# A change to a kernel

A Trainium2 kernel in Tile for eight cores. Each change is traced through the code before it is run; then its result is given, and at the end why.

## The inputs

From the reference program:

~~~python
D_MODEL = 1024
BATCH = 1
SEQ = 1024
DEPTH = 2
CHUNK = 64
HEAD_DIM = 64
A_Q_HEADS = 6
A_KV_HEADS = 2
A_GROUP = A_Q_HEADS // A_KV_HEADS
WINDOW = 128
A_PREV_CHUNKS = WINDOW // CHUNK - 1
A_BAND = (A_PREV_CHUNKS + 1) * CHUNK
B_HEADS = 6
B_QK_DIM = 32
B_V_DIM = 2 * B_QK_DIM
Q_BLOCK = 128
POOL_WINDOWS = (2, 4, 8, 16)
C_GROUPS = len(POOL_WINDOWS)
C_GROUP_DIM = 64
A_WIDTH = A_Q_HEADS * HEAD_DIM
B_WIDTH = B_HEADS * B_V_DIM
C_WIDTH = C_GROUPS * C_GROUP_DIM
MIX_WIDTH = A_WIDTH + B_WIDTH + C_WIDTH
IN_SPLITS = (A_Q_HEADS * HEAD_DIM, A_KV_HEADS * HEAD_DIM, A_KV_HEADS * HEAD_DIM,
             B_HEADS * 2 * B_QK_DIM, B_HEADS * 2 * B_QK_DIM, B_WIDTH, C_WIDTH)
IN_WIDTH = sum(IN_SPLITS)
IN_OFFSETS = tuple(int(v) for v in np.cumsum(IN_SPLITS)[:-1])
N_REL_BUCKETS = 32
REL_MAX_DISTANCE = 128
N_ATTN_HEADS = A_Q_HEADS + B_HEADS
D_FF = 2816
CONV_WIDTH = 3
LN_EPS = 1e-5
SUBLN_EPS = 1e-5
NEG_INF = -1e30
ALPHA = (2 * DEPTH) ** 0.25
def setup_float32(seed: int = 0) -> dict:
    key = jax.random.key(0)
    ks = jax.random.split(key, 24)
    f32 = jnp.float32
    nrm = lambda k, shape, sc: jax.random.normal(k, shape, f32) * sc
    return {
        'x': nrm(ks[0], (BATCH, SEQ, D_MODEL), 1.0),
        'w_in': nrm(ks[1], (DEPTH, D_MODEL, IN_WIDTH), D_MODEL ** -0.5),
        'a_sink': nrm(ks[2], (DEPTH, A_Q_HEADS), 0.5),
        'lam_q1': nrm(ks[3], (DEPTH, B_QK_DIM), 0.1),
        'lam_k1': nrm(ks[4], (DEPTH, B_QK_DIM), 0.1),
        'lam_q2': nrm(ks[5], (DEPTH, B_QK_DIM), 0.1),
        'lam_k2': nrm(ks[6], (DEPTH, B_QK_DIM), 0.1),
        'b_subln_g': 1.0 + nrm(ks[7], (DEPTH, B_V_DIM), 0.02),
        'c_pool_w': nrm(ks[8], (DEPTH, C_GROUPS, C_GROUP_DIM, C_GROUP_DIM), C_GROUP_DIM ** -0.5),
        'c_scale': 1.0 + nrm(ks[9], (DEPTH, C_WIDTH), 0.1),
        'w_o': nrm(ks[10], (DEPTH, MIX_WIDTH, D_MODEL), BETA * MIX_WIDTH ** -0.5),
        'ln1_g': 1.0 + nrm(ks[11], (DEPTH, D_MODEL), 0.02),
        'ln1_b': nrm(ks[12], (DEPTH, D_MODEL), 0.02),
        'w_up': nrm(ks[13], (DEPTH, D_MODEL, 2 * D_FF), D_MODEL ** -0.5),
        'conv_w': nrm(ks[14], (DEPTH, CONV_WIDTH, 2 * D_FF), CONV_WIDTH ** -0.5),
        'conv_b': nrm(ks[15], (DEPTH, 2 * D_FF), 0.02),
        'w_down': nrm(ks[16], (DEPTH, D_FF, D_MODEL), BETA * D_FF ** -0.5),
        'ln2_g': 1.0 + nrm(ks[17], (DEPTH, D_MODEL), 0.02),
        'ln2_b': nrm(ks[18], (DEPTH, D_MODEL), 0.02),
        'rel_bias': nrm(ks[19], (N_REL_BUCKETS, N_ATTN_HEADS), 0.5),
    }
def setup_float32(seed=0):
    import zlib
    import numpy as np
    out = dict(_drawn_inputs(seed))
    spreads = {}
    factors = {'a_sink': 8.0,
     'lam_q1': 8.0,
     'lam_k1': 3.223,
     'lam_q2': 3.785,
     'lam_k2': 3.257,
     'b_subln_g': 8.0,
     'conv_b': 6.463}
    for name, (base, spread) in spreads.items():
        noise = np.random.default_rng([zlib.crc32(name.encode()), seed]).standard_normal(out[name].shape)
        drawn = base * np.exp(spread * noise) if base else spread * noise
        out[name] = jnp.asarray(drawn.astype(out[name].dtype))
    for name, factor in factors.items():
        out[name] = (out[name] * factor).astype(out[name].dtype)
    return out
def setup_inputs():
    return {k: jnp.asarray(v).astype(jnp.bfloat16) for k, v in setup_float32(0).items()}
~~~

## The kernel

This version passes the check below. Parts that the changes do not touch are left out, as marked.

~~~python
import math
from contextlib import ExitStack
import numpy as np
import concourse.bass as bass
from concourse import mybir
from concourse.kernels.custom_comms.operand import DstId, remote_transfer
from concourse.libnrt import PhysicalAddress, get_dma_mask_from_physical, logical_to_physical_core_id
BF = mybir.dt.bfloat16
F32 = mybir.dt.float32
AF = mybir.ActivationFunctionType
ALU = mybir.AluOpType
AX = mybir.AxisListType
NP_BF = mybir.dt.np(BF) if hasattr(mybir.dt, "np") else None
ENG = {mybir.EngineType.PE, mybir.EngineType.Activation, mybir.EngineType.DVE, mybir.EngineType.Pool,
       mybir.EngineType.SP}
GROUP = [list(range(8))]
NEG = -1e30
ALPHA = 4.0 ** 0.25
FT = [(0, 128), (128, 128), (256, 96)]
def input_shard_spec():
    c = ("core_a", "core_b", "hbm")
    return {"w_down": (None, c, None)}
def _bucket(rel):
    n = np.abs(rel)
    large = 8 + (np.log(np.maximum(n, 1).astype(np.float32) / np.float32(8))
                 / np.float32(math.log(16)) * np.float32(8)).astype(np.int32)
    large = np.minimum(large, 15)
    return np.where(rel > 0, 16, 0) + np.where(n < 8, n, large)
# ... lines 29 to 51 left out
def kernel(tc, ins, outs):
# ... lines 53 to 60 left out
    with (
# ... lines 62 to 67 left out
        tc.tile_pool(name="dram", bufs=1, space=bass.MemoryType.DRAM) as dp,
        tc.manual_schedule(engines=ENG),
    ):
        def bank(b, nb=1, dt=F32):
            n = 512 * nb * (1 if dt == F32 else 2)
            return pp.tile([128, n], dt, name=f"b{b}", tag=f"b{b}_{nb}_{dt}", offset=2048 * b)
        class Coll:
            def __init__(self, outs_, sems):
                self.st, self.outs, self.got = ExitStack(), outs_, set()
                self.cc = self.st.enter_context(tc.collective(replica_groups=GROUP, shared_outs=outs_, sems=sems))
            def send(self, i, src, **kw):
                self.cc.remote_dma_broadcast_einops(self.outs[i], src, remote_sem=self.cc.sems[i], **kw)
            def acquire(self, i):
                if i in self.got:
                    return
                self.got.add(i)
                self.cc.wait_inc(self.cc.sems[i], 16, acquire=[self.outs[i]])
            def close(self):
                for i in range(len(self.outs)):
                    if i not in self.got:
                        self.acquire(i)
                self.st.close()
        def open_kv():
            halall = ap.tile([128, 8, 256], BF, name="halall")
            halc = ap.tile([128, 8, 64], BF, name="halc")
            kvf = ap.tile([128, 6144], BF, name="kvall", tag="xa")
            k0 = kvf[:, 0:1024].rearrange("p (r f) -> p r f", r=8)
            k12 = kvf[:, 1024:3072].rearrange("p (r f) -> p r f", r=8)
            va = kvf[:, 3072:6144].rearrange("p (r f) -> p r f", r=8)
            return (halall, halc, (k0, k12[:, :, 0:128], k12[:, :, 128:256]), va,
                    Coll([k0, va, halc[:], halall[:], k12], 5))
        kvs = open_kv()
        rb = cp.tile([32, 12], BF, name="rb")
        nc.scalar.dma_start(out=rb[:], in_=ins["rel_bias"][:, :])
        oh = cp.tile([32, 384], BF, name="oh")
        nc.scalar.dma_start(out=oh[:], in_=d_id[0:32, 256:640])
        ids = cp.tile([128, 704], BF, name="ids")
# ... lines 105 to 107 left out
        x_sb = ap.tile([128, 1024], BF, name="x_sb", tag="mixT")
        WG = ((1024, 1408), (640, 1024), (1408, 1792), (1792, 2048), (384, 640), (0, 384))
        def load_win(l, groups=WG, w=None):
            if w is None:
                w = wp.tile([128, 8, 2048], BF, name="w_in", tag="w_in")
            src = ins["w_in"][l].rearrange("(k p) n -> p k n", p=128)
            for a, b in groups:
                nc.sync.dma_start(out=w[:, :, a:b], in_=src[:, :, a:b])
            return w
# ... lines 117 to 119 left out
        flag = cp.tile([128, 3], F32, name="flag")
        sq_ = nc.gpsimd
        rb15 = cp.tile([128, 12], BF, name="rb15")
        warmj = cp.tile([128, 512], BF, name="junk")
# ... lines 124 to 126 left out
        misc = cp.tile([128, 256], F32, name="misc")
        sink = cp.tile([128, 2, 6], BF, name="sink")
        lams = cp.tile([128, 4, 2, 32], BF, name="lams")
        rows = cp.tile([70, 128], BF, name="rows")
        cvr = cp.tile([8, 704], BF, name="cvr")
        wbd = cp.tile([128, 2, 2, 128], BF, name="wbd")
        nc.vector.memset(wbd[:].rearrange("p a b c -> p (a b c)").bitcast(F32), 0.0)
        def load_lams():
            nc.gpsimd.dma_start(out=misc[:], in_=d_misc[bass.ds(notfirst, 1), :, :].rearrange("o p f -> p (o f)"))
        def load_lam():
            for i, n in enumerate(("lam_q1", "lam_k1", "lam_q2", "lam_k2")):
                nc.sync.dma_start(out=lams[:, i], in_=ins[n][:, :].unsqueeze(0).to_broadcast([128, 2, 32]))
        def load_rows():
            for i in range(2):
                nc.sync.dma_start(out=wbd[64 * i:64 * i + 64, :, :, 64 * i:64 * i + 64].rearrange("p l t d -> p (l t) d"),
                              in_=ins["c_pool_w"][:, :, :, :].rearrange("l (t g) c d -> g c (l t) d", g=2)[i])
            nc.sync.dma_start(out=sink[:], in_=ins["a_sink"][:, :].unsqueeze(0).to_broadcast([128, 2, 6]))
        def load_vec():
            nc.gpsimd.dma_start(out=rows[64:68, :], in_=ins["c_scale"][:, :].rearrange("l (k p) -> (l k) p", p=128))
            nc.gpsimd.dma_start(out=rows[68:70, 0:64], in_=ins["b_subln_g"][:, :])
            nc.gpsimd.dma_start(out=rows[68:70, 64:128], in_=ins["b_subln_g"][:, :])
            for i, n in enumerate(("ln1_g", "ln1_b", "ln2_g", "ln2_b")):
                nc.gpsimd.dma_start(out=rows[16 * i:16 * i + 16, :], in_=ins[n][:, :].rearrange("l (k p) -> (l k) p", p=128))
        gB = cp.tile([128, 1024], BF, name="gB")
        bB = cp.tile([128, 1024], BF, name="bB")
        def load_late():
            for gu in range(2):
                off = pid * 352 + 2816 * gu
                nc.sync.dma_start(out=cvr[0:6, 352 * gu:352 * gu + 352],
                                  in_=ins["conv_w"][:, :, :].rearrange("l i n -> (l i) n")[:, bass.ds(off, 352)])
                nc.sync.dma_start(out=cvr[6:8, 352 * gu:352 * gu + 352], in_=ins["conv_b"][:, bass.ds(off, 352)])
            nc.sync.dma_start(out=gB[:], in_=ins["ln2_g"][1:2, :].to_broadcast([128, 1024]))
            nc.sync.dma_start(out=bB[:], in_=ins["ln2_b"][1:2, :].to_broadcast([128, 1024]))
        def gate(dst, after):
            nc.gpsimd.tensor_copy(dst, after)
        def load_wo(l, after):
            wo = wp.tile([128, 8, 1024], BF, name="w_o", tag="w_o")
            gate(wo[:, 0, 0:1], after)
            nc.sync.dma_start(out=wo[:], in_=ins["w_o"][l].rearrange("(k p) n -> p k n", p=128))
            return wo
        def load_wu(l):
            wu = wp.tile([128, 8, 704], BF, name="w_up", tag="w_up")
            src = ins["w_up"][l].rearrange("(k p) n -> p k n", p=128)
            for gu in range(2):
                nc.sync.dma_start(out=wu[:, :, 352 * gu:352 * gu + 352],
                                  in_=src[:, :, bass.ds(pid * 352 + 2816 * gu, 352)])
            return wu
        def load_wd(l, after):
            wd = wp.tile([128, 3, 1024], BF, name="w_dn", tag="w_dn")
            gate(wd[:, 0, 0:1], after)
            nc.sync.dma_start(out=wd[:, 0:2, :], in_=ins["w_down"][l, 0:256, :].rearrange("(k p) n -> p k n", p=128))
            nc.sync.dma_start(out=wd[0:96, 2, :], in_=ins["w_down"][l, 256:352, :])
            return wd
        w_o, w_u, w_d = {}, {}, {}
        mhalf = cp.tile([128, 8], F32, name="mhalf")
        nc.vector.memset(mhalf[:], -0.5)
        junk = warmj
        mone = cp.tile([128, 2], F32, name="mone")
        nc.vector.memset(mone[:], -1.0)
        tiny = cp.tile([128, 2], F32, name="tiny")
        nc.vector.memset(tiny[:], 0.0)
        qbp = cp.tile([128, 6, 2, 2, 64], BF, name="qbp")
        nc.vector.memset(qbp[:].rearrange("p a b c d -> p (a b c d)").bitcast(F32), 0.0)
        akx = cp.tile([128, 2, 2, 384], BF, name="akx")
        nc.vector.memset(akx[:].rearrange("p a b c -> p (a b c)").bitcast(F32), 0.0)
        twl = cp.tile([128, 2, 64], BF, name="twl")
        lamc = cp.tile([128, 2], F32, name="lamc")
        nc.vector.memset(lamc[:], 1.0)
        def warm(n, b=7):
            p = bank(b)
            for _ in range(n):
                nc.tensor.matmul(p[:], junk[:, 0:128], junk[:], start=True, stop=True)
        def table(f):
            nc.scalar.activation(tiny[:, 1:2], tiny[:, 0:1], f)
        def transpose_in(src, evac, b0):
            for j in range(4):
                p = bank(b0[j], 1, BF)
                for k in (2 * j, 2 * j + 1):
                    nc.tensor.transpose(p[:, (k - 2 * j) * 128:(k - 2 * j + 1) * 128], src[k // 4][:, k % 4 * 128:(k % 4 + 1) * 128], ident)
                evac(p, j)
# ... lines 207 to 211 left out
        lsb = cp.tile([12, 384], BF, name="lsb")
        nc.vector.tensor_copy(lsb[:], p[0:12, 0:384])
        ldr = dp.tile([12, 384], BF, name="ldr")
        nc.sync.dma_start(out=ldr[:], in_=lsb[:])
        load_win(0, WG[1:3], w_in[0])
        near = ap.tile([64, 12, 192], BF, name="near", tag="actT")
        lap = ldr[:]
        def load_near(h0, c0):
            nc.sync.dma_start(out=near[:, h0:h0 + 6, c0:192],
                              in_=bass.AP(lap.tensor, lap.offset + 64 + c0 + h0 * 384, [[1, 64], [384, 6], [1, 192 - c0]]))
        load_near(6, 0)
        xT = ap.tile([128, 8, 128], BF, name="xT", tag="xT", bufs=2)
        def ev0(p, j):
            dst = xT[:, 2 * j:2 * j + 2, :].rearrange("p k s -> p (k s)")
            (nc.scalar.copy if j % 2 else nc.vector.tensor_copy)(dst, p[:, 0:256])
        transpose_in((x_sb[:, 0:512], x_sb[:, 512:1024]), ev0, (0, 1, 2, 3))
        warm(4)
        biasA = cp.tile([128, 6, 132], BF, name="biasA")
        biasB = cp.tile([128, 6, 1024], BF, name="biasB")
        tmpl = ap.tile([128, 2048], BF, name="tmpl", tag="xb")
# ... lines 232 to 235 left out
        rbf = cp.tile([128, 6], F32, name="rbf")
        nc.vector.tensor_copy(rbf[:], rb15[:, 6:12])
        def bias_far():
            for h in range(6):
                nc.vector.tensor_scalar_add(biasB[:, h, :], tmpl[:, bass.ds((7 - pid) * 64, 1024)], rbf[:, h:h + 1])
        def bias_a_mm(g):
            n = 4 - 2 * g
            p = bank(4 + 2 * g)
            nc.tensor.matmul(p[:, 0:128 * n], anti, near[:, 4 * g:4 * g + n, 64:192], start=True, stop=True)
            return p[:, 0:128 * n].rearrange("p (a b) -> p a b", a=n)
        def bias_a_ev(g, p):
            hh = slice(4 * g, 6 if g else 4)
            cp_ = nc.vector.tensor_copy if g else nc.scalar.copy
            cp_(biasA[64:128, hh, 0:128], p[64:128])
            cp_(biasA[0:64, hh, 0:64], p[0:64, :, 64:128])
            if g:
                nc.vector.tensor_scalar_add(biasA[0:64, hh, 64:128], p[0:64, :, 0:64], flag[0:64, 2:3])
            else:
                nc.scalar.activation(biasA[0:64, hh, 64:128], p[0:64, :, 0:64], AF.Identity, bias=flag[0:64, 2:3])
        def bias_b_mm(g):
            p = bank((4, 5, 7)[g])
            nc.tensor.matmul(p[:, 0:384], anti, near[:, 6 + 2 * g:8 + 2 * g, :], start=True, stop=True)
            return p
        def bias_b_ev(g, p):
            nc.vector.tensor_copy(biasB[:, 2 * g:2 * g + 2, bass.ds(pid * 64 + 384, 192)],
                                  p[:, 0:384].rearrange("p (a b) -> p a b", a=2))
        vec = cp.tile([128, 70], F32, name="vec")
        lam_init = [0.8 - 0.6 * math.exp(-0.3 * l) for l in range(2)]
        def vec_params():
            p = bank(6, 1, BF)
            nc.tensor.transpose(p[:, 0:70], rows[:, :], ident[0:70, 0:70])
            nc.vector.tensor_copy(vec[:], p[:, 0:70])
            nc.vector.tensor_scalar_mul(vec[:, 64:68], vec[:, 64:68], 1.0 / ALPHA)
            for l in range(2):
                nc.vector.tensor_scalar_mul(vec[:, 68 + l:69 + l], vec[:, 68 + l:69 + l],
                                            8.0 * (1.0 - lam_init[l]) / ALPHA)
        cv = cp.tile([128, 2, 3, 8], F32, name="cv")
        def conv_params():
            p = bank(6, 1, BF)
            for gu in range(2):
                for t, (o, n) in enumerate(FT):
                    i = gu * 3 + t
                    nc.tensor.transpose(p[0:n, i * 8:i * 8 + 8], cvr[:, 352 * gu + o:352 * gu + o + n], ident[0:8, 0:8])
            pv = p[:, 0:48].rearrange("p (g t c) -> p g t c", g=2, t=3)
            nc.vector.tensor_copy(cv[:, :, 0:2, :], pv[:, :, 0:2, :])
            nc.vector.tensor_copy(cv[0:96, :, 2, :], pv[0:96, :, 2, :])
        lt = cp.tile([128, 2, 2, 32], F32, name="lt")
        ls = cp.tile([128, 2, 2], F32, name="ls")
        neglam = cp.tile([128, 2], F32, name="neglam")
        def lam_params():
            for i in range(2):
                nc.vector.tensor_tensor(out=lt[:, i], in0=lams[:, 2 * i], in1=lams[:, 2 * i + 1], op=ALU.mult)
            nc.vector.tensor_reduce(out=ls[:], in_=lt[:], axis=AX.X, op=ALU.add)
            nc.scalar.activation(ls[:], ls[:], AF.Exp)
            nc.gpsimd.tensor_tensor(out=neglam[:], in0=ls[:, 1], in1=ls[:, 0], op=ALU.subtract)
            for l in range(2):
                nc.gpsimd.tensor_scalar_add(lamc[64:128, l:l + 1], neglam[64:128, l:l + 1], -lam_init[l])
                nc.gpsimd.tensor_scalar_mul(twl[:, l, :], two, lamc[:, l:l + 1])
        def stats(z):
            st = sm.tile([128, 3, 6], F32, name="st")
            mv = sm.tile([128, 2], F32, name="mv")
            for i, (t, c0, w_) in enumerate(z):
                nc.vector.bn_stats(out=st[:, i, :], in_=t[:, 0:w_])
            nc.vector.bn_aggr(out=mv[:], in_=st[:, 0:len(z), :].rearrange("p a b -> p (a b)"))
            return mv
        def layer_norm(z):
            mv = stats(z)
            rs = sm.tile([128, 2], F32, name="rsd")
            nc.vector.tensor_scalar_add(rs[:, 0:1], mv[:, 1:2], 1e-5 / ALPHA ** 2)
            nc.gpsimd.tensor_tensor(out=rs[:, 0:1], in0=rs[:, 0:1], in1=mhalf[:, 0:1], op=ALU.pow)
            nc.vector.scalar_tensor_tensor(out=rs[:, 1:2], in0=mv[:, 0:1], scalar=-1.0, in1=rs[:, 0:1],
                                           op0=ALU.mult, op1=ALU.mult)
            return mv, rs
        def normed(z, rs, dt):
            n = [wk.tile([128, 512], dt, name=f"nrm{h}", tag=f"nrm{h}", bufs=1) for h in range(2)]
            for i, (t, c0, w_) in enumerate(z):
                dst = n[c0 // 512][:, c0 % 512:c0 % 512 + w_]
                if i == 0:
                    nc.scalar.activation(dst, t[:, 0:w_], AF.Identity, bias=rs[:, 1:2], scale=rs[:, 0:1])
                else:
                    nc.vector.tensor_scalar(dst, t[:, 0:w_], rs[:, 0:1], rs[:, 1:2], op0=ALU.mult, op1=ALU.add)
            return n
        def ln_T(z, gcol, bcol, warmup, bs):
            mv, rs = layer_norm(z)
            warm(warmup)
            n = normed(z, rs, BF)
            xt = ap.tile([128, 8, 128], BF, name="xT", tag="xT", bufs=2)
            where = {0: (0, 0), 1: (1, 0), 2: (0, 1), 3: (1, 1), 4: (2, 0), 5: (3, 0), 6: (3, 1), 7: (3, 2)}
            ps = [bank(b, 1, BF) for b in bs]
            at = [ps[b][:, o * 128:o * 128 + 128] for b, o in where.values()]
            for k in range(8):
                nc.tensor.transpose(at[k], n[k // 4][:, k % 4 * 128:k % 4 * 128 + 128], ident)
            for k in range(8):
                g, b = vec[:, gcol + k:gcol + k + 1], vec[:, bcol + k:bcol + k + 1]
                if where[k][0] % 2:
                    nc.vector.tensor_scalar(xt[:, k, :], at[k], g, b, op0=ALU.mult, op1=ALU.add)
                else:
                    nc.scalar.activation(xt[:, k, :], at[k], AF.Identity, bias=b, scale=g)
            return xt
        def residual(z, xt):
            for t, c0, w_ in z:
                for k in range(c0 // 128, (c0 + w_) // 128):
                    nc.tensor.matmul(t[:, k * 128 - c0:k * 128 - c0 + 128], xt[:, k, :], ident, start=(k * 128 == c0), stop=False,
                                     skip_group_check=True)
        for l in range(2):
            w = w_in[l]
            hal = ap.tile([128, 256], BF, name="hal")
            hcs_ = ap.tile([128, 64], BF, name="halcs")
            kst = ap.tile([128, 384], BF, name="kst")
            vst = ap.tile([128, 384], BF, name="vst")
            cx = wk.tile([128, 2, 2, 80], F32, name="cx")
            vpx = ap.tile([128, 2, 128], BF, name="vpx")
            qa = ap.tile([128, 3, 128], BF, name="qa")
            vtmp = wk.tile([128, 128], BF, name="vtmp")
            halall, halc, kT, va, cc = kvs
            P = {}
            def projT(dst, cols):
                for k in range(8):
                    nc.tensor.matmul(dst, cols(k), xT[:, k, :], start=(k == 0), stop=(k == 7))
            def projR(dst, a, b):
                for k in range(8):
                    nc.tensor.matmul(dst, xT[:, k, :], w[:, k, a:b], start=(k == 0), stop=(k == 7))
            def projs(p, c0, js):
                for i, j in enumerate(js):
                    projT(p[:, i * 128:(i + 1) * 128], lambda k: w[:, k, c0 + 128 * j:c0 + 128 + 128 * j])
            def k_proj(js, b, send):
                p, n, c0 = bank(b), 128 * len(js), 128 * js[0]
                projs(p, 1024, js)
                nc.scalar.copy(kst[:, c0:c0 + n], p[:, 0:n])
                cc.send(send, kst[:, c0:c0 + n], repeat="R p f -> S p R f")
            qn = ap.tile([128, 3, 128], BF, name="qn")
            def q_proj(js, b):
                p, n = bank(b), 128 * len(js)
                jj = slice(js[0], js[-1] + 1)
                projs(p, 640, js)
                nc.scalar.mul(qn[:, jj].rearrange("p a b -> p (a b)"), p[:, 0:n], 32.0 ** -0.5)
                for b in range(4):
                    e = nc.vector.tensor_copy if b % 2 else nc.scalar.copy
                    e(qbp[32 * b:32 * b + 32].rearrange("p (j h) s m q -> p j h s m q", h=2)[:, jj, b // 2, :, b % 2, :],
                      qn[32 * b:32 * b + 32, jj].rearrange("p j (s q) -> p j s q", s=2))
            def v_proj():
                p = bank(2)
                projR(p[:, 0:384], 1408, 1792)
                P["v"] = p
            def v_ev():
                nc.scalar.copy(vst[:], P["v"][:, 0:384])
                cc.send(1, vst[:], repeat="R p f -> S p R f")
            def kva_mm(b=7):
                p = P["kva"] = bank(b)
                projT(p[:, 0:128], lambda k: w[:, k, 384:512])
                projR(p[:, 128:256], 512, 640)
            def kva_ev():
                nc.vector.tensor_copy(hal[:], P["kva"][:, 0:256])
                cc.send(3, hal[:], repeat="R p f -> S p R f")
                for g in range(2):
                    for e in range(2):
                        nc.gpsimd.tensor_copy(akx[64 * e:64 * e + 64, g, e, :].rearrange("p (s k) -> p s k", s=2)[:, :, 0:64],
                                              hal[64 * g:64 * g + 64, 0:128].rearrange("p (s k) -> p s k", s=2))
                nc.gpsimd.tensor_copy(vpx[0:64, 0, :], hal[0:64, 128:256])
                nc.gpsimd.tensor_copy(vpx[64:128, 1, :], hal[64:128, 128:256])
            def c_half(j, b=7):
                if j == 0:
                    P["c"] = bank(b)[:, 256:512] if l == 1 else bank(b)
                projT(P["c"][:, j * 128:(j + 1) * 128], lambda k: w[:, k, 1792 + 128 * j:1920 + 128 * j])
            def c_ev_():
                pv = P["c"][:, 0:256].rearrange("p (t s k) -> p t s k", t=2, s=2)
                nc.vector.tensor_copy(hcs_[:].rearrange("p (s t k) -> p t s k", s=2, t=2), pv[:, :, :, 48:64])
                nc.scalar.copy(cx[:, :, :, 16:80], pv)
                cc.send(2, hcs_[:], repeat="R p f -> S p R f")
            def qa_mm(j):
                if j == 0:
                    P["qa"] = bank(7)
                projT(P["qa"][:, j * 128:(j + 1) * 128], lambda k: w[:, k, 128 * j:128 + 128 * j])
            def qa_ev():
                nc.vector.tensor_scalar_mul(qa[:].rearrange("p a b -> p (a b)"), P["qa"][:, 0:384], 0.125)
            hflat = halall[:].rearrange("p r f -> p (r f)")
            hcflat = halc[:].rearrange("p r f -> p (r f)")
            def halo():
                nc.gpsimd.tensor_copy(biasA[:, :, 128], sink[:, l, :])
                cc.acquire(3)
                cc.close()
                for g in range(2):
                    for e in range(2):
                        src = hflat[64 * g:64 * g + 64]
                        nc.gpsimd.tensor_copy(akx[64 * e:64 * e + 64, g, e, 64:128], src[:, bass.ds(prev * 256, 64)])
                        nc.gpsimd.tensor_copy(akx[64 * e:64 * e + 64, g, e, 128:192], src[:, bass.ds(prev * 256 + notfirst * 64, 64)])
                hv = bass.ds(prev * 256 + 128, 128)
                nc.gpsimd.tensor_copy(vpx[64:128, 0, :], hflat[0:64, hv])
                nc.gpsimd.tensor_scalar_mul(vpx[0:64, 1, :], hflat[64:128, hv], flag[64:128, 0:1])
                nc.gpsimd.tensor_scalar_mul(vtmp[0:64, :], hflat[0:64, hv], flag[0:64, 1:2])
                nc.gpsimd.tensor_add(vpx[0:64, 1, :], vpx[0:64, 1, :], vtmp[0:64, :])
            wsb = [wk.tile([128, 12, 64], BF, name="ws", tag="sg") for _ in range(2)]
            wsb.append(ap.tile([128, 1024], BF, name="ws2", tag="yo")[:, 0:768].rearrange("p (a b) -> p a b", a=12))
            vlow = ap.tile([128, 4, 384], BF, name="vlow")
            k_proj((0,), 2, 0)
            if l == 0:
                k_proj((1, 2), 5, 4)
                gate(near[:, 0, 64:65], kst[0:64, 0:1])
                gate(w[:, 0, 1792:1793], kst[:, 0:1])
                load_near(0, 64)
                load_win(0, WG[3:4], w)
                bias_far()
                lam_params()
                q_proj((0,), 3)
                q_proj((1, 2), 6)
                warm(5)
                v_proj()
                v_ev()
                bb = [bias_b_mm(g) for g in range(3)]
                bias_b_ev(0, bb[0])
                gate(w[:, 0, 384:385], vst[:, 0:1])
                load_win(0, WG[4:5], w)
                load_win(0, WG[5:], w)
                load_rows()
                load_lams()
            else:
                q_proj((0,), 3)
                k_proj((1, 2), 5, 4)
                q_proj((1, 2), 6)
            mixT = ap.tile([128, 8, 128], BF, name="mixT", tag="mixT")
            s2 = wk.tile([128, 2, 2, 80], F32, name="s2")
            s4 = wk.tile([128, 2, 2, 80], F32, name="s4")
            s8 = wk.tile([128, 2, 80], F32, name="s8")
            s16 = wk.tile([128, 2, 80], F32, name="s16")
            mean = wk.tile([128, 2, 2, 64], F32, name="mean")
            yc = wk.tile([128, 2, 128], BF, name="yc")
            mi = misc[:, 0:256].rearrange("p (t s k) -> p t s k", t=2, s=2)
            def ts(a):
                return a[:].rearrange("p t s k -> p (t s) k")
            def pool_c(part, eng=nc.gpsimd):
                if part == 0:
                    cc.acquire(2)
                    eng.tensor_scalar_mul(cx[:, :, 0, 0:16], hcflat[:, bass.ds(prev * 64, 32)].rearrange("p (t k) -> p t k", t=2),
                                          flag[:, 0:1])
                    eng.tensor_copy(cx[:, :, 1, 0:16],
                                    hcflat[:, bass.ds(prev * 64 + notfirst * 32, 32)].rearrange("p (t k) -> p t k", t=2))
                    eng.tensor_add(ts(s2)[:, :, 1:80], ts(cx)[:, :, 1:80], ts(cx)[:, :, 0:79])
                elif part == 1:
                    eng.tensor_add(ts(s4)[:, :, 3:80], ts(s2)[:, :, 3:80], ts(s2)[:, :, 1:78])
                    eng.tensor_add(s8[:, :, 7:80], s4[:, 1, :, 7:80], s4[:, 1, :, 3:76])
                elif part == 2:
                    eng.tensor_add(s16[:, :, 15:80], s8[:, :, 15:80], s8[:, :, 7:72])
                    eng.tensor_mul(mean[0:64, 0], s2[0:64, 0, :, 16:80], mi[0:64, 0])
                    eng.tensor_mul(mean[64:128, 0], s4[64:128, 0, :, 16:80], mi[64:128, 0])
                elif part == 3:
                    eng.tensor_mul(mean[0:64, 1], s8[0:64, :, 16:80], mi[0:64, 1])
                    eng.tensor_mul(mean[64:128, 1], s16[64:128, :, 16:80], mi[64:128, 1])
                    eng.tensor_sub(yc[:].rearrange("p t (s k) -> p (t s) k", s=2), ts(mean), ts(cx)[:, :, 16:80])
            nmA = sm.tile([128, 6], F32, name="nmA")
            sA = sm.tile([128, 6], F32, name="sA")
            pA = ap.tile([128, 6, 132], BF, name="pA")
            def log_mm(g, b=7):
                s = P["log", g] = bank(b)
                for j in range(3):
                    h = 3 * g + j
                    o = s[:, j * 132:j * 132 + 129]
                    nc.tensor.matmul(o, ident, biasA[:, h, 0:129], start=True, stop=False, skip_group_check=True)
                    for u in range(2):
                        nc.tensor.matmul(o[64 * u:64 * u + 64, 0:128], qa[:, h // 2, 64 * u:64 * u + 64],
                                         akx[:, g, h % 2, 128 * u:128 * u + 128], start=False, stop=True, skip_group_check=True)
            def log_max(g):
                sv = P["lv", g] = P["log", g][:, 0:396].rearrange("p (j m) -> p j m", j=3)[:, :, 0:129]
                nc.vector.tensor_reduce(out=nmA[:, 3 * g:3 * g + 3], in_=sv, axis=AX.X, op=ALU.max, negate=True)
            def log_exp(g):
                sv = P["lv", g]
                for j in range(3):
                    h = 3 * g + j
                    nc.scalar.activation(pA[:, h, 0:129], sv[:, j, :], AF.Exp, bias=nmA[:, h:h + 1],
                                         accum_out=sA[:, h:h + 1])
            def loads():
                w_o[0] = load_wo(0, hal[:, 0:1])
                w_u[0] = load_wu(0)
                w_d[0] = load_wd(0, hal[:, 0:1])
                load_late()
                w_in[1] = load_win(1, WG[:1])
            nmB = sm.tile([128, 12], F32, name="nmB")
            sB = sm.tile([128, 12], F32, name="sB")
            rB = sm.tile([128, 12], F32, name="rB")
            ss = sm.tile([128, 6], F32, name="ss")
            S, E, W, D = {}, {}, {}, {}
            def qk(i, reps=1):
                h, lo = i // 2, i % 2
                S[i] = bank(3) if lo else bank(0, 2)
                for hf in range(2 - lo):
                    c0 = 64 * hf
                    for _ in range(reps):
                        nc.tensor.matmul(S[i][:, hf * 512:(hf + 1) * 512], qbp[:, h, 1 - lo].rearrange("p m q -> p (m q)"),
                                         kT[h // 2][:, :, c0:c0 + 64], start=True, stop=True)
            def score(i):
                n = 512 if i % 2 else 1024
                sb_ = wk.tile([128, 1024], F32, name="sb_", tag="hc", bufs=3)
                nc.vector.tensor_tensor_reduce(out=sb_[:, 0:n], in0=S[i][:], in1=biasB[:, i // 2, 1024 - n:1024], scale=-1.0, scalar=3.0e38,
                                               op0=ALU.add, op1=ALU.min, accum_out=nmB[:, i:i + 1])
                S[i] = sb_
            def expo(i):
                n = 512 if i % 2 else 1024
                E[i] = wk.tile([128, 1024], BF, name=f"e{i % 2}", tag=f"ho{i % 2}")
                o, e = E[i][:, 0:n], S[i][:, 0:n]
                if i % 2 == 0:
                    o, e = o.rearrange("p (r s k) -> p s r k", r=8, s=2), e.rearrange("p (s r k) -> p s r k", r=8, s=2)
                nc.scalar.activation(o, e, AF.Exp, bias=nmB[:, i:i + 1], scale=-1.0, accum_out=sB[:, i:i + 1])
            def recip(h):
                nc.vector.reciprocal(rB[:, 2 * h:2 * h + 2], sB[:, 2 * h:2 * h + 2])
            def diag(h, e):
                D[h] = wk.tile([128, 2, 64], BF, name="dg")
                e.tensor_tensor(out=D[h][:], in0=twl[:, l, :].unsqueeze(1).to_broadcast([128, 2, 64]),
                                in1=rB[:, 2 * h:2 * h + 2].unsqueeze(2).to_broadcast([128, 2, 64]), op=ALU.mult)
            def combine(h):
                W[h] = [bank(2 if h % 2 else 4), W[4][1][:, 256:512] if (l, h) == (0, 5) else bank(5 if h < 5 else 3)]
                for r in range(4):
                    nc.tensor.matmul(W[h][1][:, 64 * r:64 * r + 64], E[2 * h + 1][:, 128 * r:128 * r + 128], D[h][:, 1, :],
                                     start=True, stop=True, skip_group_check=True)
                for r in range(8):
                    nc.tensor.matmul(W[h][0][:, 64 * r:64 * r + 64], E[2 * h][:, 128 * r:128 * r + 128], D[h][:, 0, :],
                                     start=True, stop=True, skip_group_check=True)
            def evac0(h):
                (nc.vector.tensor_copy if (l, h) == (1, 3) else nc.scalar.copy)(wsb[h % 3][:, 0:8, :], W[h][0][:].rearrange("p (r k) -> p r k", r=8))
            def evac1(h):
                nc.vector.tensor_copy(wsb[h % 3][:, 8:12, :], W[h][1][:, 0:256].rearrange("p (r k) -> p r k", r=4))
            def pair_low():
                for i in range(2):
                    src = va[0:64].rearrange("p (r i) f -> p i r f", i=2)[:, i]
                    if l == 0:
                        nc.gpsimd.tensor_copy(vlow[64 * i:64 * i + 64], src)
                    else:
                        nc.sync.dma_start(out=vlow[64 * i:64 * i + 64], in_=src)
            def pv_hi(h):
                for r in range(8):
                    nc.tensor.matmul(OB(h)[64:128], wsb[h % 3][:, r, :], va[:, r, h * 64:h * 64 + 64], start=(r == 0), stop=(r == 7),
                                     skip_group_check=True)
            def pv_lo(h):
                for r in range(4):
                    nc.tensor.matmul(OB(h)[0:64], wsb[h % 3][:, 8 + r, :], vlow[:, r, h * 64:h * 64 + 64], start=(r == 0), stop=(r == 3),
                                     skip_group_check=True)
            def pv_mm(h):
                pv_hi(h)
                pv_lo(h)
            oBs = wk.tile([128, 384], BF, name="oBs")
            jk = wk.tile([128, 64], F32, name="jk")
            def OB(h):
                return oB4[:, (h - 4) * 64:(h - 3) * 64] if h > 3 else oB[:, h * 64:h * 64 + 64]
            def square(h):
                nc.scalar.activation(jk[:], OB(h), AF.Square, accum_out=ss[:, h:h + 1])
            def rms_a(j, n=1):
                v = ss[:, 2 * j:2 * j + 2 * n]
                nc.gpsimd.tensor_scalar_add(v, v, 64e-5)
                nc.gpsimd.tensor_tensor(out=v, in0=v, in1=mhalf[:, 0:2 * n], op=ALU.pow)
            def rms_b(j):
                nc.vector.tensor_tensor(out=oBs[:, 128 * j:128 * j + 128].rearrange("p (h d) -> p h d", h=2),
                                        in0=(oB4[:, 0:128] if j == 2 else oB[:, 128 * j:128 * j + 128]).rearrange("p (h d) -> p h d", h=2),
                                        in1=ss[:, 2 * j:2 * j + 2].unsqueeze(2).to_broadcast([128, 2, 64]), op=ALU.mult)
            def rms_c(j):
                p = bank(3 if j == 1 else 2, 1, BF)
                nc.tensor.transpose(p[:, 0:128], oBs[:, j * 128:(j + 1) * 128], ident)
                nc.scalar.activation(mixT[:, 3 + j, :], p[:, 0:128], AF.Copy, scale=vec[:, 68 + l:69 + l])
            def proj_o(ks):
                for h in range(2):
                    for k in ks:
                        nc.tensor.matmul(z[h][0][:], mixT[:, k, :], w_o[l][:, k, h * 512:(h + 1) * 512],
                                         start=False, stop=(k == 5), skip_group_check=True)
            rA = sm.tile([128, 6], F32, name="rA")
            oAs = wk.tile([128, 384], BF, name="oAs")
            ptS = wk.tile([128, 768], BF, name="ptS", bufs=1)
            def a_tr():
                pts = P["pts"] = bank(7, 1, BF)
                for h in range(6):
                    nc.tensor.transpose(pts[:, h * 128:(h + 1) * 128], pA[:, h, 0:128], ident)
            def a_tr_ev():
                nc.vector.tensor_copy(ptS[:], P["pts"][:, 0:768])
                nc.vector.reciprocal(rA[:], sA[:])
            def a_pv():
                oA = P["oA"] = bank(7)
                for h in range(6):
                    for u in range(2):
                        nc.tensor.matmul(oA[64 * u:64 * u + 64, h * 64:h * 64 + 64], ptS[:, h * 128 + 64 * u:h * 128 + 64 * u + 64],
                                         vpx[:, u, h // 3 * 64:h // 3 * 64 + 64], start=True, stop=True, skip_group_check=True)
            def a_pv_ev():
                nc.vector.tensor_tensor(out=oAs[:].rearrange("p (h d) -> p h d", h=6),
                                        in0=P["oA"][:, 0:384].rearrange("p (h d) -> p h d", h=6),
                                        in1=rA[:].unsqueeze(2).to_broadcast([128, 6, 64]), op=ALU.mult)
            def a_oT():
                p = P["oT"] = bank(7, 1, BF)
                for j in range(3):
                    nc.tensor.transpose(p[:, j * 128:(j + 1) * 128], oAs[:, j * 128:(j + 1) * 128], ident)
            def a_oT_ev():
                nc.vector.tensor_scalar_mul(mixT[:, 0:3, :].rearrange("p a b -> p (a b)"), P["oT"][:, 0:384], 1.0 / ALPHA)
            def F(f, *a):
                return lambda: f(*a)
            def bam(g):
                P["ba", g] = bias_a_mm(g)
            def bae(g):
                bias_a_ev(g, P["ba", g])
            if l == 0:
                sched = {
                    (1, 0): [lambda: bias_b_ev(2, bb[2]), F(bae, 1), F(c_half, 0)], (1, 1): [F(c_half, 1)], (2, 0): [c_ev_],
                    (2, 1): [kva_mm], (3, 1): [F(pool_c, 0), kva_ev, loads, F(qa_mm, 0), F(qa_mm, 1), F(qa_mm, 2), halo],
                    (4, 1): [qa_ev, F(log_mm, 0), F(pool_c, 1)],
                    (5, 0): [F(log_max, 0)],
                    (5, 1): [F(pool_c, 2)],
                }
            else:
                sched = {
                    (1, 0): [kva_ev, c_ev_, F(qa_mm, 1)], (1, 1): [F(qa_mm, 2), halo],
                    (2, 1): [qa_ev, F(log_mm, 0), F(pool_c, 0)], (3, 0): [F(log_max, 0), F(log_exp, 0), F(pool_c, 1)],
                    (3, 1): [F(log_mm, 1)], (4, 0): [F(log_max, 1), F(pool_c, 2)],
                    (4, 1): [F(pool_c, 3)],
                }
            def slot(h, u):
                for f in sched.get((h, u), []):
                    f()
            cc.acquire(0)
            qk(0)
            qk(1)
            if l == 1:
                v_proj()
            score(0)
            if l == 0:
                vec_params()
            expo(0)
            if l == 1:
                v_ev()
            score(1)
            expo(1)
            qk(2)
            if l == 0:
                bias_b_ev(1, bb[1])
                bam(0)
                bam(1)
                bae(0)
            else:
                kva_mm(6)
            qk(3)
            if l == 1:
                c_half(0, 5)
                c_half(1)
                qa_mm(0)
            def c_mm(p):
                for t in range(2):
                    nc.tensor.matmul(p[:, t * 128:(t + 1) * 128], wbd[:, l, t, :], yc[:, t, :], start=True, stop=True)
                return p
            def c_ev(p):
                for t in range(2):
                    nc.scalar.activation(mixT[:, 6 + t, :], p[:, t * 128:(t + 1) * 128], AF.Copy,
                                         scale=vec[:, 64 + 2 * l + t:65 + 2 * l + t])
            oB = bank(6)
            for h in range(1, 6):
                score(2 * h)
                expo(2 * h)
                recip(h - 1)
                diag(h - 1, nc.vector if (l == 0 and h >= 3) or (l == 1 and h in (2, 3, 5)) else nc.gpsimd)
                if h == 1:
                    cc.acquire(4)
                if h < 5:
                    qk(2 * h + 2)
                if h >= 2:
                    evac1(h - 2)
                    evac0(h - 2)
                if h == 5:
                    z = [(bank(0), 0, 512), (bank(1), 512, 512)]
                    if l == 1:
                        residual(z, xT)
                        residual(z, xT)
                combine(h - 1)
                if h == 5:
                    if l == 1:
                        cps = c_mm(W[4][1][:, 256:512])
                        pv_mm(3)
                        log_exp(1)
                        a_tr()
                    else:
                        residual(z, xT)
                slot(h, 0)
                if h == 2:
                    cc.acquire(1)
                    pair_low()
                    pv_hi(0)
                if h == 3:
                    pv_lo(0)
                if h >= 3 and (l, h) != (1, 5):
                    pv_mm(h - 2)
                score(2 * h + 1)
                expo(2 * h + 1)
                if h == 3:
                    square(0)
                    square(1)
                if h < 5:
                    qk(2 * h + 3, 2)
                slot(h, 1)
                if h == 3 and l == 1:
                    w_d[1] = load_wd(1, va[:, 0, 0:1])
                if h == 4:
                    rms_a(0)
            KS = [(0, 1), (1, 1), (2, 2), (4, 2), (6, 2)]
            xlb = ap.tile([128, 8192], BF, name="xlb", tag="xb")
            xl = [xlb[:, 1024 * a:1024 * (a + n)].rearrange("p (r f) -> p r f", r=8) for a, n in KS]
            xk = {}
            for t, (a, n) in zip(xl, KS):
                for k in range(n):
                    xk[a + k] = t[:, :, 128 * k:128 * k + 128]
            xcc = Coll(xl, 5)
            if l == 0:
                evac1(4)
                recip(5)
                diag(5, nc.vector)
                evac0(4)
                log_mm(1, 3)
                residual(z, xT)
                combine(5)
                log_exp(0)
                log_max(1)
                oB4 = bank(4)
                pv_mm(4)
                evac1(5)
                evac0(5)
                log_exp(1)
                pv_mm(5)
                for h in range(2, 6):
                    square(h)
                rms_a(1, 2)
                pool_c(3, nc.vector)
                a_tr()
                a_tr_ev()
                cps = c_mm(bank(5))
                c_ev(cps)
                a_pv()
                a_pv_ev()
                rms_b(0)
                a_oT()
                proj_o((6, 7))
                a_oT_ev()
                rms_c(0)
                rms_b(1)
                rms_b(2)
                proj_o((0, 1, 2))
                rms_c(1)
                rms_c(2)
                proj_o((3,))
                proj_o((4, 5))
            else:
                evac1(4)
                recip(5)
                diag(5, nc.vector)
                evac0(4)
                c_ev(cps)
                combine(5)
                oB4 = bank(4)
                pv_mm(4)
                a_tr_ev()
                a_pv()
                evac1(5)
                evac0(5)
                a_pv_ev()
                a_oT()
                pv_mm(5)
                for h in range(2, 6):
                    square(h)
                rms_a(1, 2)
                rms_b(0)
                a_oT_ev()
                rms_c(0)
                proj_o((6, 7))
                rms_b(1)
                rms_b(2)
                proj_o((0, 1, 2))
                rms_c(1)
                rms_c(2)
                proj_o((3,))
                proj_o((4, 5))
            table(AF.Silu)
            x1T = ln_T(z, 8 * l, 16 + 8 * l, 10, (2, 3, 4, 5))
            for i, (a, n) in enumerate(KS):
                xcc.send(i, x1T[:, a:a + n, :].rearrange("p k s -> p (k s)"), repeat="R p f -> S p R f")
            xcc.close()
            if l == 0:
                conv_params()
            warm(8)
            if l == 0:
                gate(w_in[1][:, 0, WG[1][0]:WG[1][0] + 1], xl[4][:, 0, 0:1])
                load_win(1, WG[1:], w_in[1])
                w_o[1] = load_wo(1, xl[4][:, 0, 0:1])
            wu, wd = w_u[l], w_d[l]
            actT = ap.tile([128, 3, 1024], BF, name="actT", tag="actT")
            PIECES = [(0, 512), (512, 256), (768, 128), (896, 128)]
            rbuf = ap.tile([128, 8192], BF, name="rbuf", tag="xa")
            rss = [rbuf[:, 8 * c0:8 * (c0 + cn)].rearrange("p (r f) -> p r f", r=8) for c0, cn in PIECES]
            ycc = Coll(rss, len(PIECES))
            tiles = [(t, gu) for t in range(3) for gu in range(2)]
            hb = {tg: (6, 0, 2, 4, 6, 0)[i] for i, tg in enumerate(tiles)}
            def up_mm(hp, t, gu, ks, hfs=(0, 1)):
                o, n = FT[t]
                for hf in hfs:
                    dst = hp[hf][0:n, :] if t == 2 else hp[0:n, hf * 512:(hf + 1) * 512]
                    for k in ks:
                        nc.tensor.matmul(dst, wu[:, k, 352 * gu + o:352 * gu + o + n],
                                         xk[k][:, :, 64 * hf:64 * hf + 64],
                                         start=(k == 0), stop=(k == 7), skip_group_check=True)
            hps, sgs, hcs, hos = {}, {}, {}, {}
            def stt(out, in0, c, in1):
                nc.vector.scalar_tensor_tensor(out=out, in0=in0, scalar=c, in1=in1, op0=ALU.mult, op1=ALU.add)
            def coef(t, gu):
                n = FT[t][1]
                return [cv[0:n, gu, t, 3 * l + i:3 * l + i + 1] for i in range(3)] + [cv[0:n, gu, t, 6 + l:7 + l]]
            def tap2(t, gu, h=None):
                n, c, hp = FT[t][1], coef(t, gu), hps[(t, gu)]
                if (t, gu) not in hcs:
                    hcs[(t, gu)] = wk.tile([128, 1024], F32, name="hc", tag="hc", bufs=3)
                    hos[(t, gu)] = wk.tile([128, 1024], BF, name=f"ho{gu}", tag=f"ho{gu}")
                hc = hcs[(t, gu)]
                if h is None:
                    nc.scalar.activation(hc[0:n, :], hp[0:n, :], AF.Identity, bias=c[3], scale=c[2])
                else:
                    nc.scalar.activation(hc[0:n, 512 * h:512 * h + 512], hp[h][0:n, :], AF.Identity, bias=c[3], scale=c[2])
# ... lines 848 to 863 left out
            def silu(t):
                n = FT[t][1]
                sgs[t] = wk.tile([128, 1024], BF, name="sg", tag="sg")
                nc.scalar.activation(sgs[t][0:n, :], hos[(t, 0)][0:n, :], AF.Silu)
            def gate_mul(t, a=0, b=1024):
                n = FT[t][1]
                nat = lambda v: v[0:n, a:b].rearrange("p (s r k) -> p s r k", r=8, k=64)
                nc.vector.tensor_tensor(out=actT[0:n, t, :].rearrange("p (r s k) -> p s r k", r=8, s=2)[:, a // 512:b // 512],
                                        in0=nat(sgs[t]), in1=nat(hos[(t, 1)]), op=ALU.mult)
# ... lines 873 to 904 left out
            sbuf = ap.tile([128, 8192], BF, name="sbuf", tag="xb")
            def down_mm(q0, y, per, c0, cn, ts):
                for r in range(q0, q0 + per):
                    o = (r - q0) * cn
                    for t in ts:
                        n = FT[t][1]
                        nc.tensor.matmul(y[o // 512][:, o % 512:o % 512 + cn], actT[0:n, t, r * 128:(r + 1) * 128],
                                         wd[0:n, t, c0:c0 + cn], start=(t == 0), stop=(t == 2), skip_group_check=True)
            yb = 2
            for pi, (c0, cn) in enumerate(PIECES):
# ... lines 915 to 917 left out
                for r0_ in range(0, 8, per):
                    ys.append((r0_, (bank(yb), bank(yb + 1))))
                    yb = (yb + 2) % 8
                    if pi == 0 and r0_ < 3 * per:
                        down_mm(*ys[-1], per, c0, cn, (0, 1))
                        if r0_ < 2 * per:
# ... lines 924 to 926 left out
                    for q0, y in ys:
                        if pi == 0 and q0 < 3 * per:
                            down_mm(q0, y, per, c0, cn, (2,))
                        dst = snd[:, q0:q0 + per, :].rearrange("p r f -> p (r f)")
# ... lines 931 to 954 left out
            else:
                NP = 4
                yall = ap.tile([128, NP, 8, 1024 // NP], BF, name="yall", tag="xb")
                fcc = Coll([yall[:, q] for q in range(NP)], NP)
                mv = stats(z)
                rs = sm.tile([128, 1], F32, name="rsf")
                nc.vector.tensor_scalar_add(rs[:], mv[:, 1:2], 1e-5 / ALPHA ** 2)
                nc.gpsimd.tensor_tensor(out=rs[:], in0=rs[:], in1=mhalf[:, 0:1], op=ALU.pow)
                yo = ap.tile([128, 1024], BF, name="yo", tag="yo")
                n = [wk.tile([128, 512], F32, name=f"nrm{h}", tag=f"nrm{h}", bufs=1) for h in range(2)]
                def cen(q):
                    t, z0, w_ = z[max(0, q - 1)]
                    nc.vector.scalar_tensor_tensor(out=n[q // 2][:, q % 2 * 256:q % 2 * 256 + 256], in0=t[:, q * 256 - z0:q * 256 - z0 + 256],
                                                   scalar=mv[:, 0:1], in1=gB[:, q * 256:(q + 1) * 256], op0=ALU.subtract, op1=ALU.mult)
                def fin(q):
                    nc.vector.scalar_tensor_tensor(out=yo[:, q * 256:(q + 1) * 256], in0=n[q // 2][:, q % 2 * 256:q % 2 * 256 + 256],
                                                   scalar=rs[:, 0:1], in1=bB[:, q * 256:(q + 1) * 256], op0=ALU.mult, op1=ALU.add)
# ... lines 972 to 978 left out
                def phys(arm, rank):
                    return logical_to_physical_core_id(arm.logical - arm.logical % 8 + rank, arm.node_id_4, trn_type="TRN2")
# ... lines 981 to 1001 left out
~~~

## The check

Each version is built for the chip and then run in the instruction-level simulator with its race detector on. The run must end, and the outputs must be finite and agree with the reference within bounds. A version can fail by a data race, a semaphore race, a deadlock, NaN or inf, wrong values, a read of memory that it has not written, or a refusal by the build. The simulator fills memory that was never written with NaN and refuses most reads of bytes that still belong to an earlier tile. Tile gives a tile its slot at its first write; tiles of one tag take their slots in the order in which the code first writes them, while other ready work may be reordered; a deadlock over slots is found when the kernel is built.

## Change 1, to the kernel above

~~~diff
--- before.py
+++ after.py
@@ -395,7 +395,8 @@
                 nc.gpsimd.tensor_copy(vpx[64:128, 1, :], hal[64:128, 128:256])
             def c_half(j, b=7):
                 if j == 0:
-                    P["c"] = bank(b)[:, 256:512] if l == 1 else bank(b)
+                    P["cb"] = bank(b)
+                    P["c"] = P["cb"][:, 256:512] if l == 1 else P["cb"]
                 projT(P["c"][:, j * 128:(j + 1) * 128], lambda k: w[:, k, 1792 + 128 * j:1920 + 128 * j])
             def c_ev_():
                 pv = P["c"][:, 0:256].rearrange("p (t s k) -> p t s k", t=2, s=2)
@@ -541,7 +542,8 @@
                 e.tensor_tensor(out=D[h][:], in0=twl[:, l, :].unsqueeze(1).to_broadcast([128, 2, 64]),
                                 in1=rB[:, 2 * h:2 * h + 2].unsqueeze(2).to_broadcast([128, 2, 64]), op=ALU.mult)
             def combine(h):
-                W[h] = [bank(2 if h % 2 else 4), W[4][1][:, 256:512] if (l, h) == (0, 5) else bank(5 if h < 5 else 3)]
+                W[h] = [bank(2 if h % 2 else 4), W[4][1][:, 256:512] if (l, h) == (0, 5) else
+                        P["cb"] if (l, h) == (1, 0) else bank(5 if h < 5 else 3)]
                 for r in range(4):
                     nc.tensor.matmul(W[h][1][:, 64 * r:64 * r + 64], E[2 * h + 1][:, 128 * r:128 * r + 128], D[h][:, 1, :],
                                      start=True, stop=True, skip_group_check=True)
@@ -635,7 +637,8 @@
                 }
             else:
                 sched = {
-                    (1, 0): [kva_ev, c_ev_, F(qa_mm, 1)], (1, 1): [F(qa_mm, 2), halo],
+                    (1, 0): [kva_ev, F(c_half, 1)], (1, 1): [c_ev_, F(qa_mm, 0), halo],
+                    (2, 0): [F(qa_mm, 1), F(qa_mm, 2)],
                     (2, 1): [qa_ev, F(log_mm, 0), F(pool_c, 0)], (3, 0): [F(log_max, 0), F(log_exp, 0), F(pool_c, 1)],
                     (3, 1): [F(log_mm, 1)], (4, 0): [F(log_max, 1), F(pool_c, 2)],
                     (4, 1): [F(pool_c, 3)],
@@ -667,8 +670,6 @@
             qk(3)
             if l == 1:
                 c_half(0, 5)
-                c_half(1)
-                qa_mm(0)
             def c_mm(p):
                 for t in range(2):
                     nc.tensor.matmul(p[:, t * 128:(t + 1) * 128], wbd[:, l, t, :], yc[:, t, :], start=True, stop=True)
@@ -719,7 +720,7 @@
                     square(0)
                     square(1)
                 if h < 5:
-                    qk(2 * h + 3, 2)
+                    qk(2 * h + 3, 1 if l == 1 and h < 4 else 2)
                 slot(h, 1)
                 if h == 3 and l == 1:
                     w_d[1] = load_wd(1, va[:, 0, 0:1])
~~~

### Trace

1. The hunks, in order.
- `c_half`: the bank tile now has the name `P["cb"]`. `P["c"]` is still its columns 256:512 in layer 1 and the whole tile in layer 0.
- `combine`: for `(l, h) == (1, 0)` the low output uses `P["cb"]` (bank 5) instead of a new `bank(5)`.
- `sched` for layer 1: `c_half(1)` goes to slot (1,0). `c_ev_` goes to (1,1), with `qa_mm(0)` before `halo`. `qa_mm(1)` and `qa_mm(2)` go to (2,0). Banks 5 and 7, semaphores 2 and 3, and the tiles `hcs_`, `cx`, `qa` are involved.
- Before the loop: `c_half(1)` and `qa_mm(0)` are removed.
- `qk(2 * h + 3, ...)`: one repetition instead of two in layer 1 for h = 1, 2, 3; bank 3.

2. Name and definition order of `P["cb"]`. `P = {}` is new in each layer. In layer 1 `c_half(0, 5)` runs after `qk(3)`, before the `for h in range(1, 6)` loop, and its j is 0, so it sets `P["cb"]`. The first `combine(h - 1)` with h = 1 is `combine(0)`, which reads that name afterwards. In layer 0 the condition `(1, 0)` is false, and `c_half` there takes `bank(7)` and uses columns 0:256 as before. The moved `F(c_half, 1)` has j = 1, so its default b = 7 allocates nothing. The names hold.

3. Columns within bank 5 in layer 1. `P["c"]` is columns 256:512. j = 0 writes 256:384 and j = 1 writes 384:512. `combine(0)` writes `W[0][1][:, 64 * r:64 * r + 64]` for r = 0..3: 0:64, 64:128, 128:192, 192:256. The first tile column of the pooling part is 256, so nothing overlaps. `evac1(0)` reads `W[h][1][:, 0:256]` and `c_ev_` reads `P["c"][:, 0:256]`, which is bank columns 256:512. Each reader finds the right bytes.

4. Does a `start=True` in the shared bank spoil another accumulation? The Trainium skill's PSUM page says that a first matmul clears the written-bits of the whole 2 KiB bank in the quadrants written, not the data, and that an open group in that bank then overwrites its partial sum. The TensorE order is:
- `c_half(0)`, eight matmuls k = 0..7, ending with `stop=(k == 7)`;
- `kva_mm` has already run in bank 6; then `qk(4)` in banks 0 and 1;
- `combine(0)`: four matmuls in bank 5, each with `start=True, stop=True`, then eight in bank 4;
- `c_half(1)`, eight matmuls k = 0..7 in bank 5.

No group is open when another starts. After `combine(0)` the bits of 256:384 are clear, but nothing accumulates there again. `c_half(1)` starts at k = 0 and its k = 1..7 find their own bits set, with no other bank-5 matmul between them. The sums are intact. Matmuls start and complete in program order, by the same skill's TensorE page.

5. Could the group check refuse this? `combine` carries `skip_group_check=True`; `c_half` does not, but its groups are closed before and after. The shape of a plain group following `combine` in the other half of one bank also occurs in `c_mm(W[4][1][:, 256:512])`, which is a closed one as well. No open group exists for a check to object to.

6. Lifetime of bank 5. Before `c_half(0, 5)` the tag of `bank(5)` was held by `k_proj((1, 2), 5, 4)`, whose last reader is `nc.scalar.copy(kst[...])`, issued earlier. The next tile of the tag is `W[1][1]`, first written by `combine(1)` at h = 2. Accessors of `P["cb"]` in code order: `c_half(0)`, `combine(0)`, `c_half(1)` in slot (1,0), `c_ev_` in slot (1,1), and `evac1(0)` at h = 2. At h = 2 the lines `evac1(h - 2)` and `evac0(h - 2)` stand before `combine(h - 1)`. So the release precedes the new first write in code order. The tile is not read under `P["cb"]` afterwards: `combine` uses it only for h = 0.

7. Is there a wait cycle? VectorE in layer 1: `score(2)`, `recip(0)`, the `hal` copy of `kva_ev`, `score(3)`, the `hcs_` copy, then `score(4)` at h = 2, `recip(1)`, `diag(1)` (vector, since h = 2), `evac1(0)`. The `hcs_` copy needs `c_half(1)`, which on TensorE follows `combine(0)`. `combine(0)` needs `E[0]`, `E[1]` and `D[0]`; `diag(0)` is on GpSimd at h = 1, before the halo waits. TensorE then meets `qk(5)` in bank 3, which needs `score(3)` (issued earlier on VectorE and needing only `qk(3)`). `qa_mm(0)` in bank 7 comes next, then at h = 2 `qk(6)`, which needs `score(4)`; `score(4)` follows the `hcs_` copy and needs only `qk(4)`. `combine(1)` then needs `evac1(0)` and `c_ev_`, neither of which waits for a later matmul. Every arrow points back in code order, so no cycle appears.

8. The collective. `halo` calls `cc.acquire(3)` and `cc.close()`, which acquires every index not yet taken. Index 0 is taken before `qk(0)` and index 4 at h = 1. The sends: 0 and 4 from `k_proj`, 1 from `v_ev`, 3 from `kva_ev` in slot (1,0), and 2 from `c_ev_`. Slot (1,1) is `[c_ev_, F(qa_mm, 0), halo]`, so send 2 is issued before the close. Would a core block its own send 2 behind another core's wait? Send 2 needs `hcs_`, hence `c_half(1)` and `combine(0)`, and those depend only on indices 0 and, for h up to 1, earlier data. No core's send 2 depends on its own `halo`, so all eight sends go out. Each semaphore still receives one send per core and one wait of 16; nothing is added to the counts.

9. Consumers of `cx`. `c_ev_` writes `cx[:, :, :, 16:80]` in slot (1,1). `pool_c(0)` is in slot (2,1) and writes columns 0:16 and then reads 0:80. The producer remains earlier, and `cc.acquire(2)` there returns at once.

10. Bank 7 and `qa`. `qa_mm(0)` allocates `P["qa"] = bank(7)` in slot (1,1); j = 1 and 2 fill 128:384 in slot (2,0), which is called after `combine(1)`. `qa_ev` in slot (2,1) reads 0:384, all written by then. Its three groups are sequential. `log_mm(0)` takes bank 7 next, after `qa_ev`. No `warm`, `c_half` or other bank-7 user stands between (1,1) and (2,1) in layer 1. Operands `w` and `xT` live on: `xT` is still read by `residual(z, xT)` at h = 5. The new key (2,0) is visited by `slot(h, 0)`.

11. Bank conflicts in bank 5. Could ScalarE's `nc.scalar.copy(cx[...], pv)` read while VectorE's `evac1(0)` reads the other half? The skill's PSUM page says that any two different engines in one bank and quadrant collide, reads included. Both accesses are on one tile, and Tile orders any pair of engines on one bank within a tensor. The same covers TensorE's `c_half(1)` against readers: no reader of `P["cb"]` is issued before it. Sharing one tile object, rather than two tiles, is what keeps these accesses in one tracked tensor.

12. `qk` repetitions. The second pass wrote the same product with `start=True, stop=True` over the same columns. With one pass, `S[5]`, `S[7]` and `S[9]` are still complete; for h = 4 two passes remain. Values do not move.

13. Correction to step 12: h = 1, 2, 3 give `qk(5)`, `qk(7)` and `qk(9)`, and h = 4 gives `qk(11)`; the list was right and the last one keeps its two passes.

14. Weighing. No fault was found. The riskiest new access is the low half of `combine(0)` written into the bank that holds the half-finished pooling projection. It closes because `c_half(0)` has ended by `stop=(k == 7)`, the columns are disjoint, and `evac1(h - 2)` stands before `combine(h - 1)` for the reuse of the slot. The forecast is that the version passes, with some doubt left for same-bank read ordering between ScalarE and VectorE.

Verdict before the run: it passes the check (chance of passing: 90 in 100).

### Result

The version passed the check.

## Why change 1 passed

A near version deadlocked:

~~~text
concourse.bass_interp.DeadlockException: Deadlock detected!
Tile b5_1547 (needed by I-1548, InstMatmult from kernel.py::546) is waiting for a slot of tag 'b5_1_dt.float32' of pool 'ps' (bufs=1); all of that tag's slots are held by b5_1525.
If the tiles on a line above must be live at the same time, raise bufs= for their tag or give some of them another tag.
If tiles on the same bytes must be live at the same time, give one of them other bytes, for example with offset= or a larger ring window.
Core 0, ins I-1549, InstMatmult from kernel.py::546 deadlocked waiting for instruction I-1548, InstMatmult from kernel.py::546 to start in instruction I-1549
[cut]
~~~

From that version to this one:

~~~diff
--- before.py
+++ after.py
@@ -396,5 +396,6 @@
             def c_half(j, b=7):
                 if j == 0:
-                    P["c"] = bank(b)[:, 256:512] if l == 1 else bank(b)
+                    P["cb"] = bank(b)
+                    P["c"] = P["cb"][:, 256:512] if l == 1 else P["cb"]
                 projT(P["c"][:, j * 128:(j + 1) * 128], lambda k: w[:, k, 1792 + 128 * j:1920 + 128 * j])
             def c_ev_():
@@ -542,5 +543,6 @@
                                 in1=rB[:, 2 * h:2 * h + 2].unsqueeze(2).to_broadcast([128, 2, 64]), op=ALU.mult)
             def combine(h):
-                W[h] = [bank(2 if h % 2 else 4), W[4][1][:, 256:512] if (l, h) == (0, 5) else bank(5 if h < 5 else 3)]
+                W[h] = [bank(2 if h % 2 else 4), W[4][1][:, 256:512] if (l, h) == (0, 5) else
+                        P["cb"] if (l, h) == (1, 0) else bank(5 if h < 5 else 3)]
                 for r in range(4):
                     nc.tensor.matmul(W[h][1][:, 64 * r:64 * r + 64], E[2 * h + 1][:, 128 * r:128 * r + 128], D[h][:, 1, :],
~~~

The easiest place to break is bank 5 in layer 1. `combine(0)` now runs between `c_half(0, 5)` and `F(c_half, 1)` in slot (1,0).

The near version gave `combine` its own `bank(5)`. The message says tile b5_1547, needed by I-1548, waits for a slot of tag `b5_1_dt.float32` (`bufs=1`) held by b5_1525. The held tile is the one that `c_half(0, 5)` opened: the only allocation that the repair changes is that of `combine` at `(l, h) == (1, 0)`, and the tag's previous tile there is the projection's. Its remaining users, `c_half(1)` and `c_ev_`, stand after `combine(0)` in the code. `c_half(1)` is TensorE work behind the waiting matmul, so the slot could never be released.

`P["cb"] if (l, h) == (1, 0)` prevents this: `combine(0)` writes columns 0:256 of the live tile and asks for no second slot. The projection has columns 256:512, and both groups are closed when the other starts. The tile's last reader, `evac1(0)`, precedes `combine(1)`, which asks for the next `bank(5)`.

The kernel before change 1 took a new tile too, but ran `c_half(1)` before the loop. Only the copies of `c_ev_` in slot (1,0) still had to use the old tile. They run on VectorE and ScalarE, read a finished tile and need nothing from TensorE behind the waiting `combine(0)`, so they could release the slot.

The message gives the limit: one slot (`bufs=1`), held by b5_1525. Tile releases a tile only after all its accessors. The deciding order is in the code.

The trace in hindsight. The forecast was right. Steps 3, 4 and 6 decided it: disjoint columns, closed groups, and `evac1(h - 2)` before the next `bank(5)`. Step 7 is false in "needing only `qk(3)`" and "needs only `qk(4)`": both scores also read `biasB` and take an `hc` slot (`bufs=3`), so `score(3)` also waits for `expo(0)` and `score(4)` for `expo(1)`. Both stand earlier, so no cycle follows. Step 8 is false in "depend only on indices 0": `combine(0)` stands behind `qk(4)` on TensorE, which reads `kT[1]` and so needs index 4; send 4 was issued earlier. On step 14's doubt about same-bank reads, the check reported no fault; whether the simulator models bank collisions is not shown, and the version was not run on a chip.

To carry over. When a matmul group is moved past another that allocates the same single-slot PSUM tag, list the held tile's remaining users. If one follows the new tile's first write on TensorE and `tc.manual_schedule` fixes that engine's order, as here, expect a slot deadlock; sharing the tile on disjoint columns with closed groups is one way to avoid it.
